# A change to a kernel

A Trainium2 kernel in raw Bass. Each change is traced through the code before it is run; then its result is given, and at the end why.

## The inputs

From the reference program:

~~~python
D_MODEL = 1024
BATCH = 1
SEQ = 256
DEPTH = 1
N_MEM = 256
SC_WIDTH = D_MODEL
SC_KERNEL = 3
CF_WIDTH = D_MODEL
CF_KERNEL = 31
XA_HEADS = 4
XA_HEAD_DIM = D_MODEL // XA_HEADS
PEER_HEADS = 8
PEER_NKEYS = 128
PEER_TOPK = 16
PEER_QDIM = 256
PEER_HALF = PEER_QDIM // 2
PEER_EXPERTS = PEER_NKEYS * PEER_NKEYS
PEER_CHUNK = 128
IN_COLS = 3 * SC_WIDTH + 2 * CF_WIDTH + 2 * D_MODEL
EPS = 1e-6
N_HEADS_A = 8
N_KV_A = 2
HEAD_DIM_A = 64
WINDOW = 128
BLOCK = 128
N_HEADS_B = 8
QK_NOPE = 64
QK_ROPE = 32
V_DIM_B = 64
Q_LORA = 256
KV_LORA = 128
ROPE_THETA = 10000.0
D_FF = 4 * D_MODEL
WIDTH_A = N_HEADS_A * HEAD_DIM_A
WIDTH_B = N_HEADS_B * V_DIM_B
KV_WIDTH_A = N_KV_A * HEAD_DIM_A
Q_HEAD_B = QK_NOPE + QK_ROPE
KV_HEAD_B = QK_NOPE + V_DIM_B
SPLITS = (D_MODEL, D_MODEL, WIDTH_A, KV_WIDTH_A, KV_WIDTH_A, Q_LORA, KV_LORA, QK_ROPE)
D_IN = int(sum(SPLITS))
SPLIT_IDX = tuple(int(i) for i in np.cumsum(SPLITS)[:-1])
_drawn_inputs = setup_inputs
def setup_inputs(seed=0):
    out = dict(first_inputs(seed))
    for name, value in second_inputs(seed + 1).items():
        if name != "x":
            out[name + "_2"] = value
    return out
def setup_inputs(seed=0):
    import zlib
    import numpy as np
    out = dict(_drawn_inputs(seed))
    spreads = {}
    factors = {'cf_b_pw1': 2.769,
     'cf_ln_g': 2.745,
     'cf_ln_b': 2.704,
     'norm_xa_g': 5.932,
     'norm_mem_g': 4.809,
     'q_a_norm_2': 7.439,
     'kv_a_norm_2': 4.657,
     'post_norm_mix_2': 3.743,
     'pre_norm_mlp_2': 12.825,
     'post_norm_mlp_2': 16.539,
     'sinks_2': 5.993}
    for name, (base, spread) in spreads.items():
        noise = np.random.default_rng([zlib.crc32(name.encode()), seed]).standard_normal(out[name].shape)
        drawn = base * np.exp(spread * noise) if base else spread * noise
        out[name] = __import__('jax').numpy.asarray(drawn.astype(out[name].dtype))
    for name, factor in factors.items():
        out[name] = (out[name] * factor).astype(out[name].dtype)
    return out
~~~

## The kernel

This version passes the check below. Parts that the changes do not touch are left out, as marked.

~~~python
from contextlib import ExitStack
import concourse.bass as bass
from concourse import mybir
F32, F32R, BF16 = mybir.dt.float32, mybir.dt.float32r, mybir.dt.bfloat16
I32, U32 = mybir.dt.int32, mybir.dt.uint32
ALU = mybir.AluOpType
ACT = mybir.ActivationFunctionType
AX = mybir.AxisListType.X
P = 128
SEQ = 256
D = 1024
DT = D // P
NC = SEQ // P
EPS = 1e-6
SCK, CFK = 3, 31
XH, XHD = 4, 256
PH, NKEYS, TOPK = 8, 128, 16
HA, HDA, KVA = 8, 64, 2
HB, NOPE, ROPE = 8, 64, 32
QHB, KVHB = NOPE + ROPE, 128
# ... lines 21 to 39 left out
VEC_AT, NVEC = {}, 0
# ... lines 41 to 44 left out
CONST_AT, NCONST = {}, 0
# ... lines 46 to 48 left out
def plan():
    p = []
    def add(weight, blocks, name, per, engine, first=0):
        for n, b in enumerate(blocks):
            p.append((weight, b, [(name, first + n * per + j) for j in range(per)], engine))
    def other(name, n, engine, first=0):
        p.append((None, 0, [(name, first + i) for i in range(n)], engine))
# ... lines 56 to 70 left out
    other("xpv", XH, "dve")
    add("w_xo", range(4), "xo", 2, "dve")
    for pair in range(PAIRS):
        add("w_peer_q", [2 * pair, 2 * pair + 1], "pq", 2, "act", 4 * pair)
        other("score", NC, "act", NC * pair)
        if pair == 0:
            other("htok", 4, "act")
    other("yt", 4, "dve")
    p.append(("w_in_2", 10, [("ka", 0), ("va", 0), ("va", 1)], "act"))
    add("w_in_2", [11], "cq", 2, "act")
    p.append(("w_in_2_tail", 0, [("ckv", 0), ("kr", 0)], "act"))
    add("w_in_2", [8, 9], "qa", 2, "act")
# ... lines 83 to 92 stand in the diff
    add("w_o_b_2", range(2), "ob", 4, "dve")
    add("w_out_2", range(4), "wo", 2, "act")
    for half in range(2):
# ... lines 96 to 98 left out
PLAN = plan()
LOADS = [(weight, b) for weight, b, _, _ in PLAN if weight]
LOAD_AT = {key: i for i, key in enumerate(LOADS)}
TILES = [(name, i, engine) for _, _, tiles, engine in PLAN for name, i in tiles]
TILE_AT = {(name, i): t for t, (name, i, _) in enumerate(TILES)}
LAST_TILE = [TILE_AT[tiles[-1]] for weight, _, tiles, _ in PLAN if weight]
LOAD_OF = {tile: LOAD_AT[weight, b] for weight, b, tiles, _ in PLAN if weight for tile in tiles}
FREE_ORDER = []
_seen = {"act": 0, "dve": 0}
for _, _, _e in TILES:
    _seen[_e] += 1
# ... lines 110 to 121 stand in the diff
         ("mix2", 8), ("kv_a", 1), ("q_a", 2), ("post_mix", 8), ("mlp", 8), ("post_mlp", 8)]
SQUARES = [(name, k) for name, k in NORMS if name != "ln_mean"]
ROOTS = [name for name, _ in NORMS if name != "ln_mean"]
NORM_AT = {name: i for i, (name, _) in enumerate(NORMS)}
NORMED = {}
_n = 0
for _name, _k in NORMS:
    if _name not in ("ln_mean", "xa", "mlp"):
        _n += _k
        NORMED[_name] = _n
SPLITS = {"h1": (8, 0, 0, None), "mem": (8, 1, 0, None), "sc": (8, 0, 0, ("gcf", 7)), "pw": (8, 1, 0, ("v", 7)),
          "merge": (8, 0, 0, ("sc", 7)), "xa": (8, 1, 0, ("pw", 7)), "o": (8, 0, 0, ("mix", 7)),
          "peer": (8, 1, 0, ("q", 7)), "h2": (8, 0, 0, ("xo", 7)), "kv": (1, 1, 0, ("pq", 15)),
          "q": (2, 1, 1, ("pq", 15)), "oa": (4, 1, 0, ("qb", 7)), "ob": (4, 1, 4, ("qb", 7)),
# ... lines 136 to 139 left out
for _name, (_k, _, _, _) in SPLITS.items():
# ... lines 141 to 144 left out
    return sum(n for _, n in SQUARES[:ROOTS.index(name)]) + k + 1
def split_count(name, k):
    return SPLIT_ENDS[name] - SPLITS[name][0] + k + 1
UNITS = [("x", h) for h in range(XH)] + [("a", h) for h in range(HA)] + [("b", h) for h in range(HB)]
PV_TILES = {"x": "xpv", "a": "apv", "b": "bpv"}
PHASES = [range(0, XH), range(XH, len(UNITS))]
U2 = NC * SEQ
def two_blocks(nc, T):
    ctx = ExitStack()
    with ctx:
        def sem(name):
            return ctx.enter_context(nc.semaphore(name))
        def sb(name, words, dt=F32):
            return ctx.enter_context(nc.sbuf_tensor(name, [P, words], dt))
        W = DT * SEQ
        CFW, CXW = CFK - 1 + SEQ, SCK - 1 + SEQ
# ... lines 161 to 163 left out
        x_hi = [sb("x_hi_a", W, F32R), sb("x_hi_b", W, F32R)]
        x_lo = [sb("x_lo_a", W, F32R), sb("x_lo_b", W, F32R)]
        vec = sb("vec", NVEC)
        const = sb("const", NCONST)
        subkeys = sb("subkeys", 2 * NKEYS)
        x_res = sb("x_res", W)
        h_norm = sb("h_norm", W)
# ... lines 171 to 218 left out
        (gate_a, gate_b, q_a, k_a, v_a, c_q, c_kv, k_r, q_b, k_b, v_b, o_a) = shared(
            ("gate_a", W, F32), ("gate_b", W, F32), ("q_a", 4 * SEQ, F32), ("k_a", KVA * SEQ, F32),
            ("v_a", NC * P, F32), ("c_q", 2 * SEQ, F32), ("c_kv", SEQ, F32), ("k_r", SEQ, F32),
            ("q_b", HB * SEQ, F32), ("k_b", HB * SEQ, F32), ("v_b", NC * D, F32), ("o_a", 4 * SEQ, F32))
# ... lines 223 to 229 left out
        STAT, SCORE, TRANS = psum[4], psum[5:7], (psum[7], psum[4])
        Y_ACC = psum[5:7]
        def v(name, i=0, n=1):
            at = VEC_AT[name] + i
            return vec[:, at:at + n]
# ... lines 235 to 239 left out
        def ct(buf, i, width=SEQ):
            return buf[:, i * width:(i + 1) * width]
# ... lines 242 to 246 left out
        x_hi_ready = sem("x_hi_ready")
        x_lo_ready = sem("x_lo_ready")
        relu_ready = sem("relu_ready")
        hid_ready = sem("hid_ready")
        vec_landed = sem("vec_landed")
        const_landed = sem("const_landed")
# ... lines 253 to 256 left out
        out_stored = sem("out_stored")
        filled = sem("filled")
        acc_ready = sem("acc_ready")
        acc_freed = {"act": sem("acc_freed_by_act"), "dve": sem("acc_freed_by_dve")}
        squared = sem("squared")
        stat_ready = sem("stat_ready")
# ... lines 263 to 269 stand in the diff
        rope_arg = sem("rope_arg")
        rope_ready = sem("rope_ready")
        cf_ready = sem("cf_ready")
        merged = sem("merged")
        residual_added = sem("residual_added")
# ... lines 275 to 302 left out
        def done(ins, s, n=1):
            ins.then_inc(s, n)
            key = id(s)
            counts[key] = counts.get(key, 0) + n
            return s, counts[key]
        def wait_drained(eng, name, i):
            engine, n = FREE_ORDER[TILE_AT[name, i]]
            eng.wait_ge(acc_freed[engine], n)
        def wait_tile(eng, name, i):
            eng.wait_ge(acc_ready, TILE_AT[name, i] + 1)
# ... lines 313 to 315 left out
        def w_lo_split(eng, api, i):
            eng.wait_ge(w_hi_ready, i + 1)
            if i >= RING:
                eng.wait_ge(acc_ready, LAST_TILE[i - RING] + 1)
            api.tensor_tensor(ring(w_lo, i), ring(raw, i), ring(w_hi, i).bitcast(F32),
                              ALU.subtract).then_inc(w_lo_ready[LO_BY[i][0]], 1)
        block = ctx.enter_context(nc.Block())
        @block.sync
        def _(sp):
            sp.dma_start(x_res[:].rearrange("p (t s) -> p t s", t=DT),
                         T["x_t"].rearrange("(t p) s -> p t s", p=P)).then_inc(x_landed, 16)
            def load(i):
                name, b = LOADS[i]
                if i >= RING:
# ... lines 330 to 337 stand in the diff
                         T["mem_t"].rearrange("(t p) s -> p t s", p=P)).then_inc(mem_landed, 16)
            sp.dma_start(pos_i, T["positions_2"].to_broadcast([P, SEQ])).then_inc(pos_landed, 16)
            sp.dma_start(pos_ci[:], T["positions_col"]).then_inc(pos_landed, 16)
# ... lines 341 to 350 stand in the diff
            g.memset(mean_d[:], 1.0 / D).then_inc(filled, 1)
            g.memset(mean_q[:], 1.0 / 256).then_inc(filled, 1)
            g.memset(mean_kv[:], 1.0 / 128).then_inc(filled, 1)
            g.memset(zeros[:], 0.0).then_inc(filled, 1)
            g.memset(cf_in[:].rearrange("p (t s) -> p t s", t=DT)[:, :, 0:CFK - 1], 0.0).then_inc(filled, 1)
            g.memset(cx_in[:].rearrange("p (t s) -> p t s", t=DT)[:, :, 0:SCK - 1], 0.0).then_inc(filled, 1)
            g.memset(eps[:], EPS).then_inc(filled, 1)
            n_lo = [0]
            def subtract_to(last):
                while n_lo[0] <= min(last, len(LOADS) - 1):
# ... lines 361 to 363 left out
            subtract_to(BEFORE_GATHERS)
            def gathers(step, stage_at, u_head, v_head):
# ... lines 366 to 369 left out
                pool.wait_ge(staged, step * 2 + (u_head is not None) if v_head is not None else 1)
# ... lines 371 to 396 left out
            for u in range(XH, XH + HA):
                _, h = UNITS[u]
# ... lines 399 to 401 left out
                g.tensor_scalar(ct(alibi, u % 2, U2), dist[:], -float(2.0 ** (-(h + 1.0) * 8.0 / HA)), None,
                                ALU.mult).then_inc(alibi_scaled, 1)
# ... lines 404 to 407 left out
        def _(pe):
            tile = [0]
            def open_tile(name, i):
                t = tile[0]
                assert TILE_AT[name, i] == t, (name, i, t)
                if t >= 4:
                    engine, n = FREE_ORDER[t - 4]
                    pe.wait_ge(acc_freed[engine], n)
                tile[0] += 1
                return ACC[t % 4]
# ... lines 418 to 422 left out
            def halves(x, k, cols=slice(0, SEQ)):
                _, pair, first, _ = SPLITS[x]
                pe.wait_ge(x_lo_ready, split_count(x, k))
# ... lines 426 to 431 left out
            def linear(name, which, wname, b, x, kt, cols, lo=0, rows=P, first_k=0, after=None):
                w = slot(wname, b)
                for j, i in enumerate(which):
# ... lines 435 to 439 left out
                    mm.then_inc(acc_ready, 1)
# ... lines 441 to 466 left out
            def attention(units, beside=lambda i: None):
                units = list(units)
                for i in range(len(units) + 3):
# ... lines 470 to 500 left out
                    if i >= 3:
# ... lines 502 to 505 left out
                        out = open_tile(PV_TILES[kind], h)
                        if kind == "x":
                            parts = [(ct(out, d), v_mem, D, h * XHD + d * P, P) for d in range(2)]
                        elif kind == "a":
                            r = slice(HDA * (h % 2), HDA * (h % 2) + HDA)
                            parts = [(out[r, 0:SEQ], v_a, P, (h // 4) * HDA, HDA)]
                        else:
                            r = slice(NOPE * (h % 2), NOPE * (h % 2) + NOPE)
                            parts = [(out[r, 0:SEQ], v_b, D, h * KVHB + NOPE, NOPE)]
                        for dst, values, row, at, width in parts:
                            for m in range(2):
                                mm = nc.tensor.matmul(dst, values[:, m * row + at:m * row + at + width], ct(pt, m),
                                                      start=(m == 0), stop=(m == 1))
# ... lines 519 to 525 stand in the diff
                linear("a", range(2 * b, 2 * b + 2), "w_in", 12 + b, "h1", DT, 256)
                if b == 1:
                    stat_sq("mem")
            for b in range(4):
                for name, first in (("c", 4), ("x", 8), ("b", 0)):
                    linear(name, range(2 * b, 2 * b + 2), "w_in", first + b, "h1", DT, 256)
            for name, first in (("gsc", 20), ("gcf", 24)):
                for b in range(4):
                    linear(name, range(2 * b, 2 * b + 2), "w_in", first + b, "h1", DT, 256)
            layer("k", "w_kv", "mem")
            for b in range(4):
                w = slot("w_kv", 4 + b)
                for c in range(NC):
                    out = open_tile("v", NC * b + c)
                    for k in range(DT):
                        mm = three(out[:, 0:256], halves("mem", k, slice(c * P, (c + 1) * P)),
                                   [half[:, k * 256:(k + 1) * 256] for half in w], k == 0, k == DT - 1)
                    mm.then_inc(acc_ready, 1)
            stat("ln_mean", lambda k: pe.wait_ge(cf_ready, k + 1), cf_acc)
            for b in range(4):
                linear("sc", range(2 * b, 2 * b + 2), "sc_w_out", b, "sc", DT, 256)
                if b == 1:
                    stat_sq("ln_var")
            layer("pw", "cf_w_pw2", "pw")
# ... lines 550 to 555 stand in the diff
                for b in (2 * pair, 2 * pair + 1):
                    linear("pq", range(2 * b, 2 * b + 2), "w_peer_q", b, "peer", DT, 256)
                if pair == 0:
                    pe.wait_ge(subkeys_landed, 16)
                wait_drained(pe, "pq", 4 * pair + 3)
                for c in range(NC):
                    out = open_tile("score", NC * pair + c)
                    for j in range(4):
                        mm = nc.tensor.matmul(out[:, j * P:(j + 1) * P], ct(q_peer, 4 * pair + j)[:, c * P:(c + 1) * P],
                                              subkeys[:, (j % 2) * NKEYS:(j % 2 + 1) * NKEYS], start=True, stop=True)
                    mm.then_inc(acc_ready, 1)
                for n in range(4 if pair == 0 else 0):
                    c, half = divmod(n, 2)
                    out = open_tile("htok", n)
# ... lines 570 to 572 left out
                    mm.then_inc(acc_ready, 1)
# ... lines 574 to 589 left out
            for c in range(NC):
# ... lines 591 to 597 left out
                for half in range(2):
# ... lines 599 to 602 left out
                    mm.then_inc(acc_ready, 1)
# ... lines 604 to 607 left out
            for c in range(NC):
# ... lines 609 to 612 left out
                mm.then_inc(acc_ready, 1)
# ... lines 614 to 621 left out
            for h in range(HB):
                out = open_tile("kn", h)
                three(out[0:NOPE, 0:SEQ], [half[:, h * KVHB:h * KVHB + NOPE] for half in w], halves("kv", 0),
                      True, True).then_inc(acc_ready, 1)
            for c in range(NC):
                for part in range(2):
                    out = open_tile("vb", 2 * c + part)
                    three(out[:, :], halves("kv", 0, slice(c * P, (c + 1) * P)),
                          [half[:, part * 512:(part + 1) * 512] for half in w], True, True).then_inc(acc_ready, 1)
            rot = k_of("rot")[NOPE:QHB, 0:QHB]
            wait_drained(pe, "kr", 0)
            out = open_tile("krot", 0)
            nc.tensor.matmul(out[0:QHB, 0:SEQ], rot, k_r[NOPE:QHB, :], start=True, stop=True).then_inc(acc_ready, 1)
            w = slot("w_q_b_2", 0)
            for h in range(HB):
                out = open_tile("qb", h)
                for k in range(2):
# ... lines 639 to 655 stand in the diff
            layer("wo", "w_out_2", "wo", after=stat_after("post_mix"))
            for half in range(2):
                for b in range(8):
                    if (half, b) == (0, 1):
                        stat_sq("mlp")
                    linear("up", range(FH * half + 2 * b, FH * half + 2 * b + 2), "w_up_2", 8 * half + b, "mlp", DT, 256)
# ... lines 662 to 666 left out
        def _(act):
            s = nc.scalar
            def square(name, ready, src):
                for k in range(dict(NORMS)[name]):
                    square_tile(name, k, ready, src)
            def square_tile(name, k, ready, src):
                if k == 0 and ROOTS.index(name):
# ... lines 674 to 685 stand in the diff
            n_hi = [0]
            def ahead(name, i):
                if (name, i) in LOAD_OF:
                    round_to(LOAD_OF[name, i] + LEAD)
            def round_to(last):
                while n_hi[0] <= min(last, len(LOADS) - 1):
                    i = n_hi[0]
                    act.wait_ge(raw_landed[i % RING], 16 * (i // RING + 1))
                    if i >= RING:
                        act.wait_ge(acc_ready, LAST_TILE[i - RING] + 1)
                    s.activation(ring(w_hi, i), ring(raw, i), ACT.Copy).then_inc(w_hi_ready, 1)
                    n_hi[0] += 1
            def normed_tile(norm_name):
                first = NORMED[norm_name] - dict(NORMS)[norm_name]
                return lambda k: act.wait_ge(normed, first + k + 1)
            def drained_tile(name, of=lambda k: k):
                return lambda k: wait_drained(act, name, of(k))
            def root(name):
                act.wait_ge(stat_ready, NORM_AT[name] + 1)
                n = ROOTS.index(name)
                if n:
                    if ROOTS[n - 1] in SCALED:
                        wait_drained(act, {"xa": "q", "mlp": "up"}[ROOTS[n - 1]], 0)
# ... lines 709 to 711 left out
            def drain(name, i, out, func=ACT.Copy, width=SEQ, bias=None, rows=slice(0, P)):
# ... lines 713 to 716 left out
            def softmax(units, beside=lambda i: None):
                units = list(units)
                for i in range(len(units) + 1):
                    if i < len(units):
                        u = units[i]
                        kind, h = UNITS[u]
                        act.wait_ge(s_front, u + 1)
                        if kind == "x" and u >= 2:
                            act.wait_ge(pt_ready, u - 1)
                        for c in range(NC):
                            at = NC * (u % 2) + c
                            p_c = ct(probs, at)
                            if kind == "x":
                                src, scale = ct(SCORE[u % 2], c), XHD ** -0.5
                            else:
                                src, scale = p_c, 1.0
                            s.activation(p_c, src, ACT.Exp, bias=neg_max[:, at:at + 1], scale=scale,
                                         accum_out=row_sum[:, at:at + 1]).then_inc(s_exp, 1)
                            if kind == "a":
                                s.activation(sink_e[:, at:at + 1], v("sinks_2", h), ACT.Exp,
                                             bias=neg_max[:, at:at + 1]).then_inc(s_sink, 1)
                    beside(i)
                    if i >= 1:
                        u = units[i - 1]
                        act.wait_ge(pt_ready, u + 1)
                        if u >= 2 and u - 2 >= units[0]:
                            kind2, h2 = UNITS[u - 2]
                            wait_tile(act, PV_TILES[kind2], h2)
                        s.activation(ct(probs_t, u % 2, U2), TRANS[u % 2][:, :], ACT.Copy).then_inc(pt_copied, 1)
# ... lines 746 to 764 left out
            s.activation(sin_t[NOPE:QHB, :], sin_t[NOPE:QHB, :], ACT.Sin).then_inc(rope_ready, 1)
            s.activation(cos_t[NOPE:QHB, :], cos_t[NOPE:QHB, :], ACT.Sin).then_inc(rope_ready, 1)
# ... lines 767 to 775 left out
            split_all("sc", drained_tile("b"), c_buf)
# ... lines 777 to 782 left out
            for b in range(2):
                ahead("sc", 2 * b)
            root("ln_var")
            for i in range(8):
                normed_tile("ln_var")(i)
                s.activation(ct(cf_acc, i), ct(sig, i), ACT.Sigmoid, bias=v("cf_ln_b", i)).then_inc(ln_sig, 1)
# ... lines 789 to 803 stand in the diff
            softmax(PHASES[0])
            split_all("o", drained_tile("xpv", lambda k: k // 2), o_x)
            for i in range(8):
                ahead("xo", i)
                square_tile("peer", i, drained_tile("xo"), x_res)
            root("peer")
            split_all("peer", normed_tile("peer"), h_norm)
            for pair in range(PAIRS):
                for i in range(4 * pair, 4 * pair + 4):
                    drain("pq", i, ct(q_peer, i))
                for c in range(NC):
                    drain("score", NC * pair + c, ct(scores, c * PAIRS + pair, 512), width=512)
                for i in range(4 if pair == 0 else 0):
# ... lines 817 to 821 left out
            def head(g_):
# ... lines 823 to 825 left out
                for k in range(TOPK):
                    act.wait_ge(v_free, g_ * TOPK + (k + 1))
                    s.activation(ct(diag, k % GR, P), ident, ACT.Copy, scale=weight[:, k:k + 1]).then_inc(diag_ready, 1)
# ... lines 829 to 837 left out
            square("final", drained_tile("yt", lambda k: 2 + k // 4), x_res)
# ... lines 839 to 844 left out
            for kv in range(KVA):
                for half in range(2):
                    ins = s.activation(ct(k_a, kv)[half * HDA:(half + 1) * HDA, :],
                                       acc("ka", 0)[kv * HDA:(kv + 1) * HDA, :], ACT.Copy)
                    if kv == KVA - 1 and half == 1:
                        ins.then_inc(acc_freed["act"], 1)
# ... lines 851 to 856 left out
            s.activation(k_r[NOPE:QHB, :], acc("kr", 0)[0:ROPE, :], ACT.Copy).then_inc(acc_freed["act"], 1)
            square("kv_a", drained_tile("ckv"), c_kv)
            for i in range(2):
                drain("qa", i, ct(q_a, i))
# ... lines 861 to 863 left out
            for i in range(2, 4):
                drain("qa", i, ct(q_a, i))
            root("q_a")
            split_all("q", normed_tile("q_a"), c_q)
            for h in range(HB):
                ahead("kn", h)
                wait_tile(act, "kn", h)
                s.activation(ct(k_b, h)[0:NOPE, :], acc("kn", h)[0:NOPE, :], ACT.Copy).then_inc(acc_freed["act"], 1)
# ... lines 872 to 874 left out
            for h in range(HB):
                ahead("qb", h)
                wait_tile(act, "qb", h)
                s.activation(ct(q_b, h)[0:QHB, :], acc("qb", h)[0:QHB, :], ACT.Copy).then_inc(acc_freed["act"], 1)
            wait_drained(act, "krot", 0)
            for h in range(HB):
                s.activation(ct(k_b, h)[NOPE:QHB, :], k_r[NOPE:QHB, :], ACT.Copy).then_inc(rope_ready, 1)
            def gate_tiles(i):
                if i % 2 == 0 and i < 16:
                    for j in (i, i + 1):
                        drain(("ga", "gb")[j // 8], j % 8, ct((gate_a, gate_b)[j // 8], j % 8))
                if i == 13:
                    split_all("oa", drained_tile("apv", lambda k: 2 * k + 1), o_a)
                if i == 16:
                    ahead("oa", 0)
            softmax(PHASES[1], gate_tiles)
            split_all("ob", drained_tile("bpv", lambda k: 2 * k + 1), o_b)
            for name, gate in (("ga", gate_a), ("gb", gate_b)):
                wait_drained(act, name, DT - 1)
# ... lines 894 to 899 left out
            for i in range(8):
                ahead("ob", i)
                split_hi("wo", i, lambda k: act.wait_ge(merged, DT + k + 1), ct(gate_a, i))
            for i in range(8):
                drain("wo", i, ct(h_norm, i))
# ... lines 905 to 912 stand in the diff
                    ahead("up", FH * half + i)
                    split_hi(f"hid{half}", i, lambda k: act.wait_ge(hid_ready, FH * half + k + 1), ct(hid, i % 4))
                for i in range(8):
                    if half == 0:
                        drain("down", i, ct(h_norm, i))
                    else:
                        ahead("down", 8 + i)
                        square_tile("post_mlp", i, drained_tile("down", lambda k: 8 + k), h_norm)
            root("post_mlp")
        @block.vector
        def _(dve):
            w_ = nc.vector
            def link(ins, s=None):
                dve.wait_ge(*done(ins, dve_step if s is None else s))
# ... lines 927 to 929 left out
            def norm(name, src, gain, dst):
                rstd_of(name)
                for i in range(NORMS[NORM_AT[name]][1]):
# ... lines 933 to 945 stand in the diff
            def norm_split(name, src, gain, dst, x):
                rstd_of(name)
                k = NORMS[NORM_AT[name]][1]
                for i in range(k + 1):
                    if i < k:
                        done(w_.scalar_tensor_tensor(out=ct(dst, i), in0=ct(src, i), scalar=v(gain, i),
                                                     in1=rstd[:], op0=ALU.mult, op1=ALU.mult), normed)
                    if i:
                        split_lo(x, i - 1, ct(dst, i - 1))
            n_lo = [0]
            def ahead(name, i):
                if (name, i) in LOAD_OF:
                    subtract_to(LOAD_OF[name, i] + LEAD)
# ... lines 959 to 965 left out
            dve.wait_ge(vec_landed, 16)
# ... lines 967 to 990 left out
            for i in range(8):
# ... lines 992 to 1001 left out
                elif i == 6:
                    dve.wait_ge(const_landed, 16)
# ... lines 1004 to 1007 left out
            def conformer_taps():
                for pair in range(4):
                    last = {}
                    for k in range(CFK):
                        for i in (2 * pair, 2 * pair + 1):
                            src = ct(cf_in, i, CFW)[:, k:k + SEQ]
                            if k == 0:
                                ins = w_.tensor_scalar(ct(cf_acc, i), src, v("cf_conv_w", i * CFK),
                                                       v("cf_conv_b", i), ALU.mult, ALU.add)
                            else:
                                dve.wait_ge(*last[i])
                                ins = w_.scalar_tensor_tensor(out=ct(cf_acc, i), in0=src,
# ... lines 1020 to 1028 left out
            for b in range(4):
                for i in range(2 * b, 2 * b + 2):
# ... lines 1031 to 1033 left out
                    dve.wait_ge(*freed(w_.tensor_tensor(ct(cx_in, i, CXW)[:, SCK - 1:], acc("x", i), ct(c_buf, i), ALU.mult)))
# ... lines 1035 to 1061 left out
            def gate_short(which):
                for i in which:
                    ahead("sc", i)
                    wait_tile(dve, "sc", i)
                    wait_drained(dve, "gsc", i)
                    freed(w_.tensor_tensor(ct(gate_sc, i), acc("sc", i), ct(gate_sc, i), ALU.mult))
            gate_short(range(4))
            norm("ln_var", sig, "cf_ln_g", sig)
            for i in range(8):
                dve.wait_ge(ln_sig, i + 1)
                link(w_.scalar_tensor_tensor(out=ct(sig, i), in0=ct(sig, i), scalar=v("cf_ln_b", i),
                                             in1=ct(cf_acc, i), op0=ALU.add, op1=ALU.mult), ln_out)
# ... lines 1074 to 1080 stand in the diff
                wait_tile(dve, "pw", i)
                wait_drained(dve, "gcf", i)
                dve.wait_ge(*freed(w_.scalar_tensor_tensor(out=ct(gate_cf, i), in0=acc("pw", i), scalar=v("cf_b_pw2", i),
                                                           in1=ct(gate_cf, i), op0=ALU.add, op1=ALU.mult)))
                link(w_.tensor_tensor(ct(gate_sc, i), ct(gate_sc, i), ct(gate_cf, i), ALU.add), merged)
# ... lines 1086 to 1107 stand in the diff
                if i == 0:
                    rstd_of("xa")
                for j in (i, i + 1):
                    wait_tile(dve, "q", j)
                    freed(w_.tensor_tensor(ct(q_x, j), acc("q", j), rstd[:], ALU.mult))
            def softmax(units, beside=lambda i: None):
                units = list(units)
                for i in range(len(units) + 3):
                    if i < len(units):
                        u = units[i]
                        kind, h = UNITS[u]
                        both = slice(NC * (u % 2), NC * (u % 2) + NC)
# ... lines 1120 to 1125 left out
                        else:
                            if u >= 2:
                                dve.wait_ge(pt_ready, u - 1)
                            if kind == "a":
                                dve.wait_ge(alibi_ready, u - XH + 1)
                                scale, bias = HDA ** -0.5, ct(alibi, u % 2, U2)
                            else:
                                scale, bias = QHB ** -0.5, k_of("causal")
# ... lines 1134 to 1136 left out
                            if kind == "a":
                                link(w_.tensor_scalar(neg_max[:, both], row_max[:, both], v("sinks_2", h), -1.0,
                                                      ALU.max, ALU.mult), s_front)
                            else:
                                link(w_.tensor_scalar(neg_max[:, both], row_max[:, both], -1.0, None, ALU.mult), s_front)
                    if 1 <= i <= len(units):
                        u = units[i - 1]
                        kind, h = UNITS[u]
                        both = slice(NC * (u % 2), NC * (u % 2) + NC)
# ... lines 1146 to 1148 left out
                            dve.wait_ge(s_sink, NC * (u - XH + 1))
                            link(w_.tensor_tensor(row_all[:, both], row_sum[:, both], sink_e[:, both], ALU.add))
                            total = row_all
# ... lines 1152 to 1158 stand in the diff
                        name = PV_TILES[kind]
                        wait_tile(dve, name, h)
                        if kind == "x":
                            freed(w_.tensor_copy(ct(o_x, h, 2 * SEQ), acc(name, h, 2 * SEQ)))
# ... lines 1163 to 1168 stand in the diff
            residual("xo")
            norm_split("peer", x_res, "norm_peer_g", h_norm, "peer")
            def top16(rows, step):
# ... lines 1172 to 1177 left out
                for call in calls:
                    for n, row in enumerate(rows):
                        if last[n] is not None:
# ... lines 1181 to 1184 left out
            FINISH_LINKS = 3
            choose_links = []
            def chain(before):
                made = [0]
                def step(ins, wait=True):
                    ins.then_inc(top_step, 1)
# ... lines 1191 to 1196 left out
            def choose(p):
# ... lines 1198 to 1227 left out
                w_.tensor_tensor(gp, fv, fv[:, :, 0:1].to_broadcast([P, 2, TOPK]), ALU.subtract).then_inc(gates_in, 1)
# ... lines 1229 to 1231 left out
            def finish(p):
                step, _ = chain(p * (choose_links[0] + FINISH_LINKS) + choose_links[0])
# ... lines 1234 to 1238 left out
                step(w_.tensor_tensor(gp, gp, gsum[:, 2:4].unsqueeze(2).to_broadcast([P, 2, TOPK]), ALU.mult))
                yield
            def choose_next(p):
                yield from finish(p)
                yield from choose(p + 1)
            ahead("pq", 0)
# ... lines 1245 to 1257 stand in the diff
                for k in range(TOPK):
                    sl = k % GR
                    dve.wait_ge(u_landed[sl], g_ * (16 * TOPK // GR) + 16 * (k // GR + 1))
                    row = rows_u[:, sl * D:(sl + 1) * D]
                    w_.scalar_tensor_tensor(out=row, in0=row, scalar=1.0, in1=h_tok[:, c * D:(c + 1) * D],
                                            op0=ALU.mult, op1=ALU.mult, accum_out=pre[:, k:k + 1]).then_inc(u_free, 1)
                    if sl == GR - 1:
                        next(pieces, None)
                for _ in pieces if last else ():
                    pass
                dve.wait_ge(gelu_done, g_ + 2)
                dve.wait_ge(diag_ready, g_ * TOPK + 1)
                w_.tensor_tensor(weight[:], gel[:], gates[:, bass.ds(g_ * TOPK, TOPK)], ALU.mult).then_inc(weight_ready, 1)
# ... lines 1271 to 1281 left out
            def pair(p, c):
# ... lines 1283 to 1285 left out
            with dve.Fori(0, PAIRS) as p:
                pair(p, 0)
# ... lines 1288 to 1291 left out
            with dve.Fori(PAIRS + 1, NC * PAIRS - 1) as p:
                pair(p, 1)
# ... lines 1294 to 1299 stand in the diff
            ahead("ka", 0)
            ahead("cq", 0)
            ahead("ckv", 0)
            norm_split("kv_a", c_kv, "kv_a_norm_2", c_kv, "kv")
            ahead("qa", 0)
            norm_split("q_a", c_q, "q_a_norm_2", c_q, "q")
            ahead("qa", 2)
            ahead("kn", 0)
            def rotate(name, i, raw_rows):
                wait_tile(dve, name, i)
                link(w_.tensor_tensor(turns[r, :], acc(name, i)[r, :], sin_t[r, :], ALU.mult))
                link(w_.tensor_tensor(raw_rows, raw_rows, cos_t[r, :], ALU.mult))
                dve.wait_ge(*freed(w_.tensor_tensor(raw_rows, raw_rows, turns[r, :], ALU.add)))
# ... lines 1313 to 1321 stand in the diff
                    wait_drained(dve, "apv", HA - 1)
# ... lines 1323 to 1329 stand in the diff
                ahead("oa", i)
                wait_tile(dve, "oa", i)
                dve.wait_ge(gates_open, 1 + i // 4)
                freed(w_.tensor_tensor(ct(gate_a, i), acc("oa", i), ct(gate_a, i), ALU.mult))
            wait_drained(dve, "oa", 7)
            for i in range(8):
# ... lines 1336 to 1338 left out
                dve.wait_ge(*freed(w_.tensor_tensor(ct(gate_b, i), acc("ob", i), ct(gate_b, i), ALU.mult)))
                link(w_.tensor_tensor(ct(gate_a, i), ct(gate_a, i), ct(gate_b, i), ALU.add), merged)
                if i:
                    split_lo("wo", i - 1, ct(gate_a, i - 1))
            split_lo("wo", 7, ct(gate_a, 7))
            for i in range(0, 8, 2):
                ahead("wo", i)
# ... lines 1346 to 1367 stand in the diff
                for i in range(FH):
                    ahead("up", FH * half + i)
                    if half == 0 and i == 0:
                        rstd_of("mlp")
                    wait_tile(dve, "up", FH * half + i)
                    if i >= 4:
                        dve.wait_ge(x_lo_ready, split_count(x, i - 4))
                    elif half:
                        dve.wait_ge(x_lo_ready, split_count("hid0", FH - 1))
                    dve.wait_ge(*freed(w_.scalar_tensor_tensor(out=turns[:], in0=acc("up", FH * half + i), scalar=0.0,
                                                               in1=rstd[:], op0=ALU.max, op1=ALU.mult)))
                    link(w_.tensor_tensor(ct(hid, i % 4), turns[:], turns[:], ALU.mult), hid_ready)
# ... lines 1380 to 1396 left out
def shape_constants():
# ... lines 1398 to 1404 left out
    half = ROPE // 2
# ... lines 1406 to 1410 left out
    out[NOPE:QHB, CONST_AT["freq"]] = np.tile(freqs, 2)
    out[:, CONST_AT["iota"]:][:, :TOPK] = np.arange(TOPK)
    return out
def kernel(**inputs):
# ... lines 1415 to 1446 left out
    T = {name: nc.dram_tensor(name + "_dram", x.shape, mybir.dt.from_np(x.dtype), kind="ExternalInput").ap()
         for name, x in arrays.items()}
    T["out_t"] = nc.dram_tensor("out_dram", (D, SEQ), F32, kind="ExternalOutput").ap()
# ... lines 1450 to 1452 left out
~~~

## The check

Each version is built for the chip and then run in the instruction-level simulator with its race detector on. The run must end, and the outputs must be finite and agree with the reference within bounds. A version can fail by a data race, a semaphore race, a deadlock, NaN or inf, wrong values, a read of memory that it has not written, or a refusal by the build. The simulator fills memory that was never written with NaN and refuses most reads of bytes that still belong to an earlier tile.

## Change 1, to the kernel above

~~~diff
--- before.py
+++ after.py
@@ -83,10 +83,11 @@
     p.append(("w_kv_b_2", 0, [("kn", i) for i in range(HB)] + [("vb", i) for i in range(4)], "act"))
     other("krot", 1, "dve")
     p.append(("w_q_b_2", 0, [("qb", i) for i in range(HB)], "act"))
-    other("qrot", HB, "dve")
     for i in range(HA + HB + 3):
         if i >= 3:
             other(("apv", "bpv")[(i - 3) // HA], 1, "dve", (i - 3) % HA)
+        if i < HB:
+            other("qrot", 1, "dve", i)
         if i % 2 == 0 and i < 16:
             add("w_in_2", [i // 2], ("ga", "gb")[i // 8], 2, "act", i % 8)
     add("w_o_a_2", range(2), "oa", 4, "dve")
@@ -110,12 +111,13 @@
     FREE_ORDER.append((_e, _seen[_e]))
 BEFORE_GATHERS = LOAD_OF["pq", 15] + LEAD
 BEFORE_ATTENTION = LOAD_OF["ga", 0] + LEAD - 1
-BESIDE_TAPS = [("w_in", b) for b in (*range(12), *range(20, 28))]
-LATE_QUERIES = range(LOAD_OF["pq", 4], BEFORE_GATHERS + 1)
+DVE_BUSY = ([("w_in", b) for b in (*range(12), *range(20, 28))]
+            + [("w_peer_q", b) for b in range(2, 6)])
+LATE_QUERIES = range(LOAD_OF["pq", 12], BEFORE_GATHERS + 1)
 LO_BY = []
 _seen = {"dve": 0, "pool": 0}
 for _i in range(len(LOADS)):
-    _e = "pool" if _i % 3 == 2 and _i not in LATE_QUERIES or LOADS[_i] in BESIDE_TAPS and _i % 3 else "dve"
+    _e = "pool" if _i % 3 == 2 and _i not in LATE_QUERIES or LOADS[_i] in DVE_BUSY else "dve"
     _seen[_e] += 1
     LO_BY.append((_e, _seen[_e]))
 NORMS = [("mix", 8), ("mem", 8), ("ln_mean", 8), ("ln_var", 8), ("xa", 8), ("peer", 8), ("final", 8),
@@ -263,7 +265,6 @@
         rooted = sem("rooted")
         mean_used = sem("mean_used")
         normed = sem("normed")
-        scaled = sem("scaled")
         ln_sig = sem("ln_sig")
         ln_out = sem("ln_out")
         dve_step = sem("dve_step")
@@ -330,8 +331,8 @@
                     engine, n = LO_BY[i - RING]
                     sp.wait_ge(w_lo_ready[engine], n)
                 sp.dma_start(ring(raw, i), T[name][b]).then_inc(raw_landed[i % RING], 16)
+            sp.dma_start(vec[:], T["vecs"]).then_inc(vec_landed, 16)
             load(0)
-            sp.dma_start(vec[:], T["vecs"]).then_inc(vec_landed, 16)
             load(1)
             sp.dma_start(const[:], T["consts"]).then_inc(const_landed, 16)
             sp.dma_start(mem_raw.rearrange("p (t s) -> p t s", t=DT),
@@ -341,10 +342,12 @@
             sp.dma_start(subkeys[:].rearrange("p (a n) -> p a n", a=2), T["subkeys_t"].rearrange("a c n -> c a n")).then_inc(subkeys_landed, 16)
             for i in range(2, len(LOADS)):
                 load(i)
-            sp.wait_ge(residual_added, 2 * DT)
-            sp.dma_start(T["out_t"].rearrange("(t p) s -> p t s", p=P),
-                         x_res[:].rearrange("p (t s) -> p t s", t=DT)).then_inc(out_stored, 16)
-            sp.wait_ge(out_stored, 16)
+            for half in range(2):
+                tiles = slice(half * DT // 2, (half + 1) * DT // 2)
+                sp.wait_ge(residual_added, DT + tiles.stop)
+                sp.dma_start(T["out_t"].rearrange("(t p) s -> p t s", p=P)[:, tiles],
+                             x_res[:].rearrange("p (t s) -> p t s", t=DT)[:, tiles]).then_inc(out_stored, 16)
+            sp.wait_ge(out_stored, 32)
         @block.gpsimd
         def _(pool):
             g = nc.gpsimd
@@ -519,7 +522,6 @@
                         mm.then_inc(acc_ready, 1)
                     beside(i)
             pe.wait_ge(filled, 6)
-            pe.wait_ge(const_landed, 16)
             stat_sq("mix")
             for b in range(4):
                 linear("g", range(2 * b, 2 * b + 2), "w_in", 16 + b, "h1", DT, 256)
@@ -550,6 +552,7 @@
             layer("mix", "w_mix_out", "merge", after=stat_after("xa"))
             layer("q", "w_q", "xa")
             wait_drained(pe, "q", 7)
+            pe.wait_ge(const_landed, 16)
             attention(PHASES[0])
             layer("xo", "w_xo", "o", after=stat_after("peer"))
             for pair in range(PAIRS):
@@ -639,17 +642,19 @@
                     at = k * HB * QHB + h * QHB
                     mm = three(out[0:QHB, 0:SEQ], [half[:, at:at + QHB] for half in w], halves("q", k), k == 0, k == 1)
                 mm.then_inc(acc_ready, 1)
-            for h in range(HB):
-                out = open_tile("qrot", h)
-                wait_drained(pe, "qb", h)
-                nc.tensor.matmul(out[0:QHB, 0:SEQ], rot, ct(q_b, h)[NOPE:QHB, :],
-                                 start=True, stop=True).then_inc(acc_ready, 1)
-            def gate_tiles(i):
+            def beside_attention(i):
+                if i < HB:
+                    out = open_tile("qrot", i)
+                    wait_drained(pe, "qb", i)
+                    nc.tensor.matmul(out[0:QHB, 0:SEQ], rot, ct(q_b, i)[NOPE:QHB, :],
+                                     start=True, stop=True).then_inc(acc_ready, 1)
+                if i == HA - 1:
+                    wait_drained(pe, "qrot", HB - 1)
+                    pe.wait_ge(rope_ready, 2 + HB)
                 if i % 2 == 0 and i < 16:
                     linear(("ga", "gb")[i // 8], range(i % 8, i % 8 + 2), "w_in_2", i // 2, "h2", DT, 256)
-            wait_drained(pe, "qrot", 7)
-            pe.wait_ge(rope_ready, 2 + HB)
-            attention(PHASES[1], gate_tiles)
+            wait_drained(pe, "qa", 3)
+            attention(PHASES[1], beside_attention)
             for name, wname in (("oa", "w_o_a_2"), ("ob", "w_o_b_2")):
                 for b in range(2):
                     linear(name, range(4 * b, 4 * b + 4), wname, b, name, 4, 512)
@@ -674,12 +679,12 @@
                     act.wait_ge(stat_ready, NORM_AT[ROOTS[ROOTS.index(name) - 1]] + 1)
                 ready(k)
                 s.activation(ct(squares, k), ct(src, k), ACT.Square).then_inc(squared, 1)
-            def split_hi(x, k, ready, src):
+            def split_hi(x, k, ready, src, **scale):
                 _, pair, first, reader = SPLITS[x]
                 if reader is not None and k == 0:
                     act.wait_ge(acc_ready, TILE_AT[reader] + 1)
                 ready(k)
-                s.activation(ct(x_hi[pair], first + k), src, ACT.Copy).then_inc(x_hi_ready, 1)
+                s.activation(ct(x_hi[pair], first + k), src, ACT.Copy, **scale).then_inc(x_hi_ready, 1)
             def split_all(x, ready, src, at=0):
                 for k in range(SPLITS[x][0]):
                     split_hi(x, k, ready, ct(src, at + k))
@@ -789,15 +794,16 @@
                 if i % 2:
                     split_hi("pw", i - 1, lambda k: act.wait_ge(ln_out, k + 1), ct(sig, i - 1))
                     split_hi("pw", i, lambda k: act.wait_ge(ln_out, k + 1), ct(sig, i))
-            for b in range(2, 4):
-                ahead("sc", 2 * b)
+                if i == 3:
+                    ahead("sc", 4)
+            ahead("sc", 6)
             for i in range(8):
                 ahead("pw", i)
                 split_hi("merge", i, lambda k: act.wait_ge(merged, k + 1), ct(gate_sc, i))
             for i in range(8):
                 ahead("mix", i)
                 square_tile("xa", i, drained_tile("mix"), x_res)
-                split_hi("xa", i, lambda k: act.wait_ge(scaled, k + 1), ct(h_norm, i))
+                split_hi("xa", i, lambda k: None, ct(x_res, i), scale=v("norm_xa_g", i))
             root("xa")
             for i in range(8):
                 ahead("q", i)
@@ -905,8 +911,9 @@
                 square_tile("post_mix", i, drained_tile("wo"), h_norm)
             root("post_mix")
             for i in range(DT):
-                split_hi("mlp", i, lambda k: act.wait_ge(scaled, DT + k + 1), ct(h_norm, i))
-                square_tile("mlp", i, lambda k: act.wait_ge(residual_added, k + 1), x_res)
+                split_hi("mlp", i, lambda k: act.wait_ge(residual_added, k + 1), ct(x_res, i),
+                         scale=v("pre_norm_mlp_2", i))
+                square_tile("mlp", i, lambda k: None, x_res)
             root("mlp")
             for half in range(2):
                 for i in range(FH):
@@ -933,13 +940,18 @@
                     tok = done(w_.scalar_tensor_tensor(out=ct(dst, i), in0=ct(src, i), scalar=v(gain, i),
                                                        in1=rstd[:], op0=ALU.mult, op1=ALU.mult), normed)
                 dve.wait_ge(*tok)
-            def split_lo(x, k, src):
+            def split_lo(x, k, src, gain=None):
                 _, pair, first, reader = SPLITS[x]
                 if reader is not None and k == 0:
                     dve.wait_ge(acc_ready, TILE_AT[reader] + 1)
                 dve.wait_ge(x_hi_ready, split_count(x, k))
-                w_.tensor_tensor(ct(x_lo[pair], first + k), src, ct(x_hi[pair], first + k).bitcast(F32),
-                                 ALU.subtract).then_inc(x_lo_ready, 1)
+                out, hi = ct(x_lo[pair], first + k), ct(x_hi[pair], first + k).bitcast(F32)
+                if gain is None:
+                    ins = w_.tensor_tensor(out, src, hi, ALU.subtract)
+                else:
+                    ins = w_.scalar_tensor_tensor(out=out, in0=src, scalar=v(gain, k), in1=hi,
+                                                  op0=ALU.mult, op1=ALU.subtract)
+                ins.then_inc(x_lo_ready, 1)
             def split_all(x, src):
                 for k in range(SPLITS[x][0]):
                     split_lo(x, k, ct(src, k))
@@ -1074,7 +1086,9 @@
                 if i % 2:
                     split_lo("pw", i - 1, ct(sig, i - 1))
                     split_lo("pw", i, ct(sig, i))
-            gate_short(range(4, 8))
+                if i == 3:
+                    gate_short(range(4, 6))
+            gate_short(range(6, 8))
             wait_drained(dve, "sc", 7)
             for i in range(8):
                 ahead("pw", i)
@@ -1086,22 +1100,16 @@
                 if i:
                     split_lo("merge", i - 1, ct(gate_sc, i - 1))
             split_lo("merge", 7, ct(gate_sc, 7))
-            def scale(gain, i):
-                return done(w_.tensor_scalar(ct(h_norm, i), ct(x_res, i), v(gain, i), None, ALU.mult), scaled)
             def residual(name, scaled_for=None):
                 for i in range(8):
                     ahead(name, i)
                     wait_tile(dve, name, i)
                     token = freed(w_.tensor_tensor(ct(x_res, i), acc(name, i), ct(x_res, i), ALU.add))
-                    if scaled_for is not None:
-                        x, gain = scaled_for
-                        if i:
-                            split_lo(x, i - 1, ct(h_norm, i - 1))
-                        dve.wait_ge(*token)
-                        scale(gain, i)
+                    if scaled_for is not None and i:
+                        split_lo(scaled_for[0], i - 1, ct(x_res, i - 1), scaled_for[1])
+                dve.wait_ge(*token)
                 if scaled_for is not None:
-                    split_lo(x, 7, ct(h_norm, 7))
-                wait_drained(dve, name, 7)
+                    split_lo(scaled_for[0], 7, ct(x_res, 7), scaled_for[1])
             residual("mix", ("xa", "norm_xa_g"))
             for i in range(0, 8, 2):
                 ahead("q", i)
@@ -1152,7 +1160,6 @@
                         link(w_.reciprocal(row_inv[:, both], total[:, both]))
                         p_u = ct(probs, u % 2, U2).rearrange("p (c s) -> p c s", c=NC)
                         link(w_.tensor_tensor(p_u, p_u, row_inv[:, both].unsqueeze(2).to_broadcast([P, NC, SEQ]), ALU.mult), p_ready)
-                    beside(i)
                     if i >= 3:
                         u = units[i - 3]
                         kind, h = UNITS[u]
@@ -1163,6 +1170,7 @@
                         else:
                             r = slice(64 * (h % 2), 64 * (h % 2) + 64)
                             freed(w_.tensor_copy(ct(o_a if kind == "a" else o_b, h // 2)[r, :], acc(name, h)[r, :]))
+                    beside(i)
             softmax(PHASES[0])
             wait_drained(dve, "xpv", XH - 1)
             split_all("o", o_x)
@@ -1245,13 +1253,13 @@
             ahead("pq", 2)
             wait_drained(dve, "score", 0)
             chosen = choose(0)
-            for i in range(4, 16, 2):
+            for i in range(4, 12, 2):
                 next(chosen)
                 ahead("pq", i)
+            for _ in chosen:
+                pass
             wait_drained(dve, "htok", 3)
             wait_drained(dve, "score", NC * PAIRS - 1)
-            for _ in chosen:
-                pass
             def products(g_, c, pieces=(), last=False):
                 pieces = iter(pieces)
                 dve.wait_ge(gelu_done, g_ + 1)
@@ -1294,6 +1302,8 @@
             pieces = finish(NC * PAIRS - 1)
             products(NC * PH - 2, 1, pieces)
             products(NC * PH - 1, 1)
+            for i in (12, 14):
+                ahead("pq", i)
             take_y(1)
             norm("final", x_res, "final_norm_g", x_res)
             norm_split("mix2", x_res, "pre_norm_mix_2", h_norm, "h2")
@@ -1313,9 +1323,9 @@
             dve.wait_ge(rope_ready, 2)
             rotate("krot", 0, k_r[r, :])
             ahead("qb", 0)
-            for h in range(HB):
-                rotate("qrot", h, ct(q_b, h)[r, :])
-            def gate_loads(i):
+            def beside_attention(i):
+                if i < HB:
+                    rotate("qrot", i, ct(q_b, i)[r, :])
                 if i % 2 == 0 and i < 16:
                     ahead(("ga", "gb")[i // 8], i % 8)
                 if i == 13:
@@ -1323,7 +1333,7 @@
                     split_all("oa", o_a)
                 if i == 17:
                     ahead("oa", 0)
-            softmax(PHASES[1], gate_loads)
+            softmax(PHASES[1], beside_attention)
             wait_drained(dve, "bpv", HB - 1)
             split_all("ob", o_b)
             for i in range(8):
@@ -1346,22 +1356,19 @@
             def post_norm(name, gain, scaled_for=None):
                 rstd_of(name)
                 for i in range(DT + 1):
-                    if scaled_for is not None and i >= 3:
-                        split_lo(scaled_for[0], i - 3, ct(h_norm, i - 3))
                     if i < DT:
                         tok = done(w_.scalar_tensor_tensor(out=ct(h_norm, i), in0=ct(h_norm, i), scalar=v(gain, i),
                                                            in1=rstd[:], op0=ALU.mult, op1=ALU.mult), normed)
+                    if i >= 2 and scaled_for is not None:
+                        split_lo(scaled_for[0], i - 2, ct(x_res, i - 2), scaled_for[1])
                     if i:
                         dve.wait_ge(*last)
                         added = done(w_.tensor_tensor(ct(x_res, i - 1), ct(x_res, i - 1), ct(h_norm, i - 1), ALU.add),
                                      residual_added)
-                    if scaled_for is not None and i >= 1:
-                        dve.wait_ge(*added)
-                        scale(scaled_for[1], i - 1)
                     last = tok
-                for i in range(DT - 2, DT) if scaled_for is not None else ():
-                    split_lo(scaled_for[0], i, ct(h_norm, i))
                 dve.wait_ge(*added)
+                if scaled_for is not None:
+                    split_lo(scaled_for[0], DT - 1, ct(x_res, DT - 1), scaled_for[1])
             post_norm("post_mix", "post_norm_mix_2", ("mlp", "pre_norm_mlp_2"))
             for half in range(2):
                 x = f"hid{half}"
~~~

### Trace

1. Hunks in order.
- PLAN: `qrot` tiles move between PV tile i-3 and the gate pair of each attention trip.
- LO_BY: all of DVE_BUSY goes to Pool; LATE_QUERIES starts at the load of `pq` 12.
- Semaphore `scaled` is removed.
- SP: `vecs` is issued before load 0; the output is stored in two halves and `out_stored` reaches 32.
- PE: the `const_landed` wait moves; `qrot` matmuls and the rope waits move into `beside_attention`; a `qa` 3 wait is added.
- ACT: `split_hi` takes a scale; `ahead("sc", 4)` moves; `xa` and `mlp` split from `x_res`.
- DVE: `split_lo` takes a gain; `gate_short` is cut in two; `residual` and `post_norm` lose `scale`; `beside(i)` follows the PV copy; `choose(0)` is exhausted earlier; `ahead("pq", 12/14)` moves behind the gathers; rotations move into attention.

2. Does tile order agree on plan, PE and drainers? Plan trip 0: qrot0, ga0, ga1. Trip 1: qrot1. Trip 2: qrot2, ga2, ga3. Trip 3: apv0, qrot3. Trip 7: apv4, qrot7. Trip 8: apv5, gb0, gb1. Trip 18: bpv7. PE opens PV at `if i >= 3`, then calls `beside(i)`, where qrot precedes the gates, so the assert in `open_tile` holds. DVE frees apv(i-3) and then, with `beside(i)` now below the copy, qrot i. That is exactly the FREE_ORDER sequence for "dve". With `beside` left above the copy, counts would have crossed. ACT frees only gates here, in order.

3. Can the four-slot ring cycle? In trip 4 the tiles are apv1, qrot4, ga4, ga5; their predecessors at t-4 are ga2, ga3, apv0, qrot3. The last is freed in DVE trip 3, which needs scores 3 and apv0 from PE trip 3, and exp 2 from ACT trip 2, issued before ACT's `beside(2)`. All lie earlier on PE. At trip 7 PE waits for qrot 7 inside its own trip. DVE trip 7 needs scores 7, apv4 and exp 6; ACT reaches exp 6 before it drains ga6/ga7. PE has issued apv4 and qrot7 by then. The exact place of scores and transposes is in left-out lines 470 to 500. The loop length of `len(units) + 3` puts scores of unit i in trip i, and no back edge shows.

4. Are attention operands ready without the old waits? "a" units read q_a, k_a and v_a. All are ACT drains, ordered ka, va, qa, so `wait_drained(pe, "qa", 3)` covers them. The first "b" unit is trip 8; trip 7 ends with `wait_drained(pe, "qrot", HB - 1)` and `rope_ready, 2 + HB`. v_b drains precede ACT's rope copies. The banks are next: STAT is psum[4] and TRANS[1] is psum[4]. The last stat there is q_a, whose reader ran before the `q` split that PE's `halves("q")` waited on. This closes the bank reuse.

5. Rotation during attention: q_b rows are written by ACT (PE waits qb i), read by the qrot matmul, then rewritten by DVE after `wait_tile(dve, name, i)`. `turns` is reused only after `dve.wait_ge(*freed(...))`. The slice `r` inside `softmax` is local to it, so `beside_attention` sees the outer `r`. sin_t and cos_t now live until trip 7; whether another buffer shares their bytes stands in left-out lines, so nothing is claimed from them.

6. Weight splits around attention: ACT's `ahead("qb", h)` rounds to the qb load + LEAD. The qb load directly precedes ga 0, so this equals BEFORE_ATTENTION and Pool can finish. The ga 0 split is Pool's, within `BEFORE_ATTENTION`; DVE has made its own splits up to there by `ahead("qb", 0)`, before its trip 1 needs PE.

7. Peer queries: blocks 2 to 5 are Pool's, and `subtract_to(BEFORE_GATHERS)` makes them before any gather. Late blocks 6, 7 and beyond are DVE's. Does DVE make block 7 before `wait_drained(dve, "score", NC * PAIRS - 1)`? The last call is `ahead("pq", 10)`, reaching block 5 + LEAD. With LEAD of at least 2, block 7 is covered. With LEAD 1, PE would wait on block 7 for ever. LEAD's value is in left-out lines; no printed line sets it at 1, so this remains a condition rather than a finding. Loads past block 7 are not needed until `ka`, and `ahead("pq", 12/14)` precedes it. ACT's rounding to block 7 + LEAD needs raw slots released by the split RING earlier, within DVE's reach for any RING of 2 or more.

8. Exhausting `chosen` early: choose(0) is for score 0, which `wait_drained(dve, "score", 0)` covers. Its unseen tail is in left-out lines. The loop calls `next` four times instead of six, so StopIteration is no nearer.

9. `xa` split: ACT's `square_tile("xa", i, drained_tile("mix"), ...)` waits for the residual add of tile i, and the split follows with `lambda k: None` on the same engine. DVE at trip i runs `split_lo(x, i-1, x_res)`. Its own add of i-1 has no direct wait, but `x_hi_ready` is raised only after ACT saw that add's completion. The Trainium skill's VectorE page warns that DRAIN alone does not protect a same-engine read after write; here the semaphore chain does. Tile 7 has `dve.wait_ge(*token)` too.

10. Operand legality and arithmetic: ACT Copy with a [P, 1] scale already appears as `scale=weight[:, k:k + 1]`. DVE computes (x·gain) - hi, the right sign; hi + lo gives gain·x. vec was waited for by DVE before the adds ACT depends on, and it was moved earlier on SP.

11. `post_norm`: trip 0 norms 0. Trip 1 norms 1 and adds 0. Trip 2 norms 2, splits 0 and adds 1. Trip 8 splits 6 and adds 7; then comes split 7. Split 0 at trip 2 needs ACT's hi 0, which needs `residual_added` 1 from trip 1. No cycle, and all eight are covered. ACT's square follows its split behind the same wait. h_norm is rewritten by `down` drains only after hid tiles that follow these adds.

12. Short gate: DVE at i == 3 does sc 4 and 5 after pw split 3; ACT at i == 3 runs `ahead("sc", 4)` after its pw splits. Before that, both need only each other's tiles up to 3. PE issues sc 4, 5 after `stat_sq("ln_var")` and before `pw`. Freed order stays sc 0 to 7.

13. Output: half 0 waits 8 + 4, half 1 waits 8 + 8; the slices are 0:4 and 4:8, and in-flight DVE adds touch other tiles. Two DMAs give 32. `const_landed`: before attention PE's stats use memset means, so the later wait precedes ident and rot.

14. Weighing: no printed line gives a race, wrong count or cycle. The riskiest new access is DVE's read of x_res in `split_lo` right after its own add, closed by `dve.wait_ge(x_hi_ready, split_count(x, k))`. Remaining risk lies in LEAD and in the longer life of sin_t and cos_t. The forecast is a pass.

Verdict before the run: it passes the check (chance of passing: 82 in 100).

### Result

The version passed the check.

## Why change 1 passed

A near version failed with a data race:

~~~text
PsumBankConflict: PSUM bank conflict (core 0): DVE READ(bank3) and the earlier PE WRITE(bank3) both use PSUM bank 3, partitions 0-31, and nothing orders them: the earlier instruction is PE instruction #4255 and engine DVE is only synchronized with PE instructions through #4238.
Prior Instruction I-6823 :  PE Matmult out=[dt.float32@bank3_set:[[512, 128], [1, 256]]] in=[dt.float32r@x_lo_a_set+512:[[2048, 128], [1, 256]], dt.float32r@w_hi_set+2560:[[6144, 128], [1, 128]]] start_tensor_calc=False stop_tensor_calc=False tile_size=(128, 128) tile_position=(0, 0) 
[cut]
~~~

From that version to this one:

~~~diff
--- before.py
+++ after.py
@@ -1161,5 +1161,4 @@
                         p_u = ct(probs, u % 2, U2).rearrange("p (c s) -> p c s", c=NC)
                         link(w_.tensor_tensor(p_u, p_u, row_inv[:, both].unsqueeze(2).to_broadcast([P, NC, SEQ]), ALU.mult), p_ready)
-                    beside(i)
                     if i >= 3:
                         u = units[i - 3]
@@ -1172,4 +1171,5 @@
                             r = slice(64 * (h % 2), 64 * (h % 2) + 64)
                             freed(w_.tensor_copy(ct(o_a if kind == "a" else o_b, h // 2)[r, :], acc(name, h)[r, :]))
+                    beside(i)
             softmax(PHASES[0])
             wait_drained(dve, "xpv", XH - 1)
~~~

The easiest place to break was the DVE's freeing order once `qrot` moved into attention. The rule comes from the code: `open_tile` waits on `acc_freed[engine]` for a count from `FREE_ORDER[t - 4]`, so the DVE must free tiles in plan order. The plan puts PV tile i-3 before `other("qrot", 1, "dve", i)`. The DVE matches that only because `beside(i)` now stands below `freed(w_.tensor_copy(...))`.

The near version called `beside(i)` above the copy. In trip 3 the DVE then frees qrot3 before apv0. The plan runs apv0, qrot3, apv1, qrot4, ga4, ga5, so ga4 reuses apv0's bank. PE's wait for apv0's count is met by qrot3's increment, and PE may write ga4 while apv0 is still to be copied.

The message fits: a PE matmul from `x_lo_a_set` and `w_hi_set`, as in a gate `linear`, writes bank3, and a DVE read of bank3 is unordered with it. It does not name the tiles; apv0 with ga4, or a later pair of that kind, is likely. The skill's PSUM page says two engines on one bank and quadrant at once collide on the chip. Neither version's run on a chip is shown (not run).

The trace in hindsight. The forecast was right. Step 2 decided it: it matched the DVE's order to FREE_ORDER and said that with `beside` above the copy "counts would have crossed", which is the near version's fault. Step 3's t-4 list for trip 4 (ga2, ga3, apv0, qrot3) recounts correctly. Steps 3, 5, 7 and 8 leaned on left-out lines: scores and transposes, the bytes of sin_t and cos_t, LEAD, and the tail of `choose`. The simulator pass settles the LEAD doubt (no hang) and the sin_t and cos_t doubt for the simulated run. Step 14 named the x_res read as riskiest, though the order of frees was the more fragile place.

To carry over. When tiles move into a loop shared by several engines and one counting semaphore stands for "slot freed", check that the freeing engine's order of increments, trip by trip, equals the planned order the waiter counts by.
